# A change to a kernel

A Trainium2 kernel in Tile. Each change is traced through the code before it is run; then its result is given, and at the end why.

## The inputs

From the reference program:

~~~python
D_MODEL = 1024
BATCH = 1
SEQ = 1024
DEPTH = 1
MLA_HEADS = 8
QK_NOPE = 64
QK_ROPE = 32
V_HEAD = 64
Q_LORA = 256
KV_LORA = 128
ROPE_THETA = 10000.0
Q_BLOCK = 128
MLA_WIDTH = MLA_HEADS * V_HEAD
RWKV_HEADS = 8
RWKV_HEAD = 64
RWKV_WIDTH = RWKV_HEADS * RWKV_HEAD
DECAY_LORA = 64
A_LORA = 64
GATE_LORA = 128
GN_EPS = 64e-5
N_BRANCHES = 2
MIX_WIDTH = MLA_WIDTH + RWKV_WIDTH
FFN_HIDDEN = 2816
CONV_WIDTH = 3
NORM_EPS = 1e-6
MLA_COLS = Q_LORA + KV_LORA + QK_ROPE
RWKV_COLS = 3 * RWKV_WIDTH + A_LORA + 2 * DECAY_LORA + 2 * GATE_LORA
GATE_COLS = N_BRANCHES * D_MODEL
IN_COLS = MLA_COLS + RWKV_COLS + GATE_COLS
kernel_name = "hybrid_mla_rwkv7_gated_encoder"
~~~

The reference program's inputs, by name, type and shape:

~~~text
x: float32 [1, 1024, 1024]
positions: int32 [1, 1024]
norm_mix_g: float32 [1, 1024]
w_in: float32 [1, 1024, 4448]
b_gate: float32 [1, 2, 1024]
q_a_norm_g: float32 [1, 256]
kv_a_norm_g: float32 [1, 128]
w_uq: float32 [1, 256, 768]
w_ukv: float32 [1, 128, 1024]
qn_norm_g: float32 [1, 64]
qr_norm_g: float32 [1, 32]
kn_norm_g: float32 [1, 64]
kr_norm_g: float32 [1, 32]
shift_mu: float32 [1, 2, 1984]
w0: float32 [1, 2, 512]
w2: float32 [1, 2, 64, 512]
a0: float32 [1, 512]
a2: float32 [1, 64, 512]
g2: float32 [1, 2, 128, 512]
k_k: float32 [1, 512]
k_a: float32 [1, 512]
r_k: float32 [1, 8, 64]
ln_x_g: float32 [1, 512]
ln_x_b: float32 [1, 512]
w_o: float32 [1, 1024, 1024]
w_merge: float32 [1, 1024, 1024]
norm_ffn_g: float32 [1, 1024]
w_ffn_gate: float32 [1, 1024, 2816]
w_ffn_up: float32 [1, 1024, 2816]
ffn_conv_w: float32 [1, 3, 2816]
ffn_conv_b: float32 [1, 2816]
w_ffn_down: float32 [1, 2816, 1024]
~~~

## The kernel

This version passes the check below. Parts that the changes do not touch are left out, as marked.

~~~python
import math
from contextlib import ExitStack
import numpy as np
import concourse.bass as bass
import concourse.tile as tile
from concourse import mybir
from concourse._compat import with_exitstack
F32 = mybir.dt.float32
R = mybir.dt.float32r
I32 = mybir.dt.int32
AF = mybir.ActivationFunctionType
ALU = mybir.AluOpType
AX_X = mybir.AxisListType.X
PSUM = bass.MemoryType.PSUM
DRAM = bass.MemoryType.DRAM
D = 1024
T = 1024
FFN = 2816
NF = FFN // 128
NCH = 16
C = 64
NPAIR = 4
DECAY = math.exp(-0.5)
# ... lines 24 to 37 stand in the diff
    ("gq1", 1), ("gq2", 1), ("gkr", 1), ("w0f", 4), ("w0b", 4), ("a0", 4), ("kk", 4), ("ka", 4), ("rk", 4),
    ("lng", 4), ("lnb", 4), ("gffn", 8), ("cw0", NF), ("cw1", NF), ("cw2", NF), ("cb", NF),
)
VOFF = {}
_o = 0
for _n, _w in VSPEC:
    VOFF[_n] = _o
    _o += _w
NVEC = _o
T_CQ, T_CKV, T_L1, T_L2, T_GF, T_GB, T_RKV, T_GATE = 0, 2, 3, 4, 5, 6, 7, 19
NT_IN = 35
@with_exitstack
def block_kernel(ctx: ExitStack, tc: tile.TileContext, a):
    nc = tc.nc
    V, S, G = nc.vector, nc.scalar, nc.gpsimd
    mult, add, sub = ALU.mult, ALU.add, ALU.subtract
    H = (slice(0, 64), slice(64, 128))
    NOSYNC = mybir.DependencyInfo(mybir.DependencyClass.NoSync, mybir.DependencyReason.DATA)
    def pool(name, bufs=1, side="left", space=bass.MemoryType.SB):
        return tc.tile_pool(name=name, bufs=bufs, side=side, space=space, reuse_waits="tile")
    def psum(name, bufs=1, side="left"):
        return tc.tile_pool(name=name, bufs=bufs, side=side, space=PSUM, reuse_waits="tile")
    cp = ctx.enter_context(pool("cp"))
    dr = ctx.enter_context(tc.tile_pool(name="dr", bufs=1, space=DRAM))
    SETS = {AF.Exp: "natural_log_exp_and_others", AF.Ln: "natural_log_exp_and_others", AF.Sigmoid: "sigmoid_and_others",
            AF.Tanh: "sigmoid_and_others", AF.Sin: "trig_and_small", AF.Silu: "silu_and_others"}
    cur = {"set": None, "load": None, "group": []}
    def act(out, in_, func, **kw):
        name = SETS.get(func)
        if name is None:
            return S.activation(out, in_, func, **kw)
        if name != cur["set"]:
            ld = S.preload_act_table_set(name)
            for g in cur["group"]:
                tc.add_manual_dep(ld.ins, g.ins.name, NOSYNC, reason="table set order")
            if cur["load"] is not None and not cur["group"]:
                tc.add_manual_dep(ld.ins, cur["load"].ins.name, NOSYNC, reason="table set order")
            cur.update(set=name, load=ld, group=[])
        i = S.activation(out, in_, func, **kw)
        tc.add_manual_dep(i.ins, cur["load"].ins.name, NOSYNC, reason="table set order")
        cur["group"].append(i)
        return i
    cst = cp.tile([128, NCONST], F32, name="cst")
    nc.sync.dma_start(cst, a["consts"])
    vec = cp.tile([128, NVEC], F32, name="vec")
    nc.sync.dma_start(vec, a["vecs"])
    ident = cst[:, C_ID:C_ID + 128]
    b64 = cst[:, C_B64:C_B64 + 128]
    ones = cst[:, C_ONE:C_ONE + 128]
    ctr = cst[:, C_CTR:C_CTR + 128]
    b16 = cst[:, C_B16:C_B16 + 128]
    eps = cst[:, C_EPS:C_EPS + 1]
    gneps = cst[:, C_GNE:C_GNE + 1]
    kkb = cst[:, C_KKB:C_KKB + 1]
    def vc(name, i=0, rows=slice(0, 128)):
        o = VOFF[name] + i
        return vec[rows, o:o + 1]
    def dt(name, shape):
        return dr.tile(shape, F32, name=name)
    d_gate = [dt(f"d_gate{j}", [128, T]) for j in range(16)]
    d_gl = [dt(f"d_gl{d}", [128, T]) for d in range(2)]
    d_rw = {q: [dt(f"d_{q}{p}", [128, T]) for p in range(NPAIR)]
            for q in ("r", "k", "v", "kk", "nb", "s0", "s1", "bo")}
    d_qh = [dt(f"d_qh{h}", [96, T]) for h in range(8)]
    d_ql = [dt(f"d_ql{h}", [96, T]) for h in range(8)]
    d_kh = [dt(f"d_kh{h}", [64, T]) for h in range(8)]
    d_kl = [dt(f"d_kl{h}", [64, T]) for h in range(8)]
    d_krh = dt("d_krh", [32, T])
    d_krl = dt("d_krl", [32, T])
    d_vh = dt("d_vh", [4, 128, 8, 128])
    d_vl = dt("d_vl", [4, 128, 8, 128])
    d_oa = [dt(f"d_oa{p}", [128, T]) for p in range(NPAIR)]
    d_ob = [dt(f"d_ob{p}", [128, T]) for p in range(NPAIR)]
    def halves(n=T):
        return [slice(i, i + 512) for i in range(0, n, 512)]
    def split(x, hi, lo, eng=None):
        S.copy(hi, x)
        (eng or G).tensor_tensor(out=lo, in0=x, in1=hi.bitcast(F32), op=sub)
    wpool = {}
    def wload(src, n, tag="w"):
        wp = wpool[0]
        raw = wp.tile([128, n], F32, tag="wraw", name=f"{tag}raw")
        nc.sync.dma_start(raw, src)
        hi = wp.tile([128, n], R, tag="whi", name=f"{tag}hi")
        lo = wp.tile([128, n], R, tag="wlo", name=f"{tag}lo")
        split(raw, hi, lo)
        return hi, lo
    def mm3(ps, wh, wl, xs, first=True, last=True):
        n = len(xs)
        for k, (xh, xl) in enumerate(xs):
            ws = slice(k * 128, (k + 1) * 128)
            for hs in halves():
                nc.tensor.matmul(ps[:, hs], wh[:, ws], xh[:, hs], start=(first and k == 0), stop=False)
                nc.tensor.matmul(ps[:, hs], wh[:, ws], xl[:, hs], start=False, stop=False)
            for hs in halves():
                nc.tensor.matmul(ps[:, hs], wl[:, ws], xh[:, hs], start=False, stop=(last and k == n - 1))
    def mm32(ps, w, x, first=True, last=True):
        for hs in halves():
            nc.tensor.matmul(ps[:, hs], w, x[:, hs], start=first, stop=last)
    def rsqrt_(out, ss, scale, bias):
        act(out, ss, AF.Ln, scale=scale, bias=bias)
# ... lines 139 to 145 stand in the diff
    for d in range(2):
        G.memset(TTt[d], 0.0)
    saR = ExitStack()
    psA = saR.enter_context(psum("psA", 2, "right"))
    hp = saR.enter_context(pool("hp", side="right"))
    hh = hp.tile([128, 8, T], R, name="hh")
    hl = hp.tile([128, 8, T], R, name="hl")
    wpool[0] = saR.enter_context(pool("wpa", 2, side="right"))
    def big():
        return psA.tile([128, T], F32, tag="b2", name="b2")
    saL = ExitStack()
    psm = saL.enter_context(psum("psm", 2))
    def mid():
        return psm.tile([128, T], F32, tag="m2", name="m2")
    with pool("xp") as xp:
        xt = xp.tile([128, 8, T], F32, name="xt")
        ss = mid()
        for k in range(8):
            nc.sync.dma_start(xt[:, k, :], a["xT"][k * 128:(k + 1) * 128, :])
            sq = xp.tile([128, T], F32, tag="xsq", name="xsq", bufs=2)
            S.activation(sq, xt[:, k, :], AF.Square)
            mm32(ss, ones, sq, k == 0, k == 7)
        rstd = xp.tile([128, T], F32, name="rstd")
        rsqrt_(rstd, ss, 1.0 / D, eps)
        for k in range(8):
            xn = xp.tile([128, T], F32, tag="xn", name="xn", bufs=2)
            V.scalar_tensor_tensor(out=xn, in0=xt[:, k, :], scalar=vc("gmix", k), in1=rstd, op0=mult, op1=mult)
# ... lines 173 to 175 left out
    tp = saL.enter_context(pool("tp", 3))
    c0 = ap_.tile([128, 16], F32, name="c0")
    om, on = VOFF["mp"], VOFF["mn"]
    V.tensor_tensor(out=c0, in0=vec[:, om:om + 16], in1=vec[:, on:on + 16], op=add)
    V.tensor_scalar(c0, c0, -1.0, 1.0, op0=mult, op1=add)
    ka1 = ap_.tile([128, 4], F32, name="ka1")
    oka = VOFF["ka"]
    V.tensor_scalar(ka1, vec[:, oka:oka + 4], -1.0, 1.0, op0=mult, op1=add)
    gqs = ap_.tile([128, 3], F32, name="gqs")
    for i, n in enumerate(("gqn", "gq1", "gq2")):
        V.tensor_scalar(gqs[:, i:i + 1], vc(n), 1.0 / math.sqrt(96.0), None, op0=mult)
    def tt(n, bufs=None, tag="tp"):
        return tp.tile([128, T], F32, tag=tag, name=n, bufs=bufs)
    def inproj(j):
        wh, wl = wload(a["w_in"][j], 1024)
        ps = big()
        mm3(ps, wh, wl, hx)
        return ps
    def shift(ps, i, out):
        S.activation(out, ps, AF.Identity, scale=c0[:, i:i + 1])
        V.scalar_tensor_tensor(out=out[:, 1:], in0=ps[:, :-1], scalar=vc("mp", i), in1=out[:, 1:], op0=mult, op1=add)
        V.scalar_tensor_tensor(out=out[:, :-1], in0=ps[:, 1:], scalar=vc("mn", i), in1=out[:, :-1], op0=mult, op1=add)
    def normed(tiles, wts, gains, n, outs):
        ssq = mid()
        for i, t in enumerate(tiles):
            sq = tt("sq")
            S.activation(sq, t, AF.Square)
            mm32(ssq, wts, sq, i == 0, i == len(tiles) - 1)
        rs = tt("rs")
        rsqrt_(rs, ssq, 1.0 / n, eps)
        for t, g, o in zip(tiles, gains, outs):
            V.scalar_tensor_tensor(out=o, in0=t, scalar=g, in1=rs, op0=mult, op1=mult)
    cosT = ap_.tile([128, T], F32, name="cosT")
    sinT = ap_.tile([128, T], F32, name="sinT")
    def rotary_tables():
        posi = tp.tile([128, T], I32, tag="tp", name="posi")
# ... lines 212 to 216 left out
        for dst, off, fin in ((sinT, 0.0, 0.0), (cosT, 0.25, 0.5 * math.pi)):
# ... lines 218 to 220 left out
            src = ang
            rest = 2 * math.pi
            for bits in (8, 8, 8, 24):
# ... lines 224 to 230 left out
                src = dst
# ... lines 232 to 241 left out
        ps = inproj(T_CQ + i)
# ... lines 243 to 245 left out
    ps = inproj(T_CKV)
# ... lines 247 to 263 left out
    def key_rope():
        kro = slice(64, 128)
        sq = tt("sqk")
        S.activation(sq[kro, :], l2[kro, :], AF.Square)
        ssq = mid()
        for hs in halves():
            nc.tensor.matmul(ssq[kro, hs], cst[kro, C_ONE:C_ONE + 64], sq[kro, hs], start=True, stop=True)
        rs = tt("rsk")
        rsqrt_(rs[kro, :], ssq[kro, :], 1.0 / 32, eps[kro])
        kr = tt("kr")
        V.scalar_tensor_tensor(out=kr[kro, :], in0=l2[kro, :], scalar=vc("gkr", 0, kro), in1=rs[kro, :], op0=mult, op1=mult)
        A_, B_ = slice(64, 96), slice(96, 128)
        ka, kb = tt("ka", 2, "hi"), tt("kb", 2, "lo")
        V.tensor_tensor(out=ka[A_, :], in0=kr[A_, :], in1=cosT[A_, :], op=mult)
        V.tensor_tensor(out=kb[A_, :], in0=kr[B_, :], in1=sinT[B_, :], op=mult)
        V.tensor_tensor(out=ka[A_, :], in0=ka[A_, :], in1=kb[A_, :], op=sub)
        V.tensor_tensor(out=ka[B_, :], in0=kr[B_, :], in1=cosT[B_, :], op=mult)
        V.tensor_tensor(out=kb[B_, :], in0=kr[A_, :], in1=sinT[A_, :], op=mult)
        V.tensor_tensor(out=ka[B_, :], in0=ka[B_, :], in1=kb[B_, :], op=add)
        krh = tp.tile([128, T], R, tag="tp", name="krh")
        krl = tp.tile([128, T], R, tag="tp", name="krl")
        split(ka[kro, :], krh[kro, :], krl[kro, :], V)
        for dst, src in ((d_krh, krh), (d_krl, krl)):
# ... lines 287 to 301 left out
        ps = mid()
# ... lines 303 to 306 left out
        ps = mid()
# ... lines 308 to 318 left out
    def mla_rope():
        qs = []
# ... lines 321 to 336 left out
    def mla_v():
        wh, wl = wload(a["w_uv"], 512)
        for kt in range(0, 8, 2):
            ps = mid()
            for j in range(2):
                ks = slice((kt + j) * 128, (kt + j + 1) * 128)
                o = ps[:, j * 512:(j + 1) * 512]
                nc.tensor.matmul(o, ckh[:, ks], wh, start=True, stop=False)
                nc.tensor.matmul(o, ckl[:, ks], wh, start=False, stop=False)
                nc.tensor.matmul(o, ckh[:, ks], wl, start=False, stop=True)
            hi = tp.tile([128, T], R, tag="hi", name="vhi", bufs=2)
            lo = tp.tile([128, T], R, tag="lo", name="vlo", bufs=2)
            S.copy(hi, ps)
            V.tensor_tensor(out=lo, in0=ps, in1=hi.bitcast(F32), op=sub)
            for dst, src in ((d_vh, hi), (d_vl, lo)):
                for j in range(2):
                    nc.sync.dma_start(dst[:, :, kt + j, :].rearrange("a p c -> p a c"),
                                      src[:, j * 512:(j + 1) * 512].bitcast(F32).rearrange("p (a c) -> p a c", a=4))
    def rw_in(p):
        rt, kt, vt = tt("rt", 1, "rt"), tt("kt", 1, "kt"), tt("vt", 1, "vt")
        shift(inproj(T_RKV + 3 * p), 4 + p, rt)
        nc.sync.dma_start(d_rw["r"][p], rt)
        shift(inproj(T_RKV + 3 * p + 1), 8 + p, kt)
        shift(inproj(T_RKV + 3 * p + 2), 12 + p, vt)
        nc.sync.dma_start(d_rw["v"][p], vt)
        return rt, kt, vt
    def rw_prep(p, rt, kt, vt):
        cs = slice(p * 128, (p + 1) * 128)
        at = tt("at", 1, "at")
        for dst, wt, src, bias, key in (
            (at, a2w[0:64, cs], l1[0:64, :], vc("a0", p), None),
            (None, a2w[64:128, cs], l1[64:128, :], vc("w0f", p), "s0"),
            (None, w2b[:, cs], l2[0:64, :], vc("w0b", p), "s1"),
        ):
            ps = mid()
            mm32(ps, wt, src)
            if dst is None:
                dst = tt("sg")
            act(dst, ps, AF.Sigmoid, bias=bias)
            if key:
                nc.sync.dma_start(d_rw[key][p], dst)
        sq = tt("sq")
        S.activation(sq, kt, AF.Square, scale=vc("kk", p))
        ssq = mid()
        mm32(ssq, b64, sq)
        nr = tt("nr")
        V.tensor_scalar(nr, ssq, 1e-24, None, op0=ALU.max)
        act(nr, nr, AF.Ln, scale=float(2.0 ** KK_SHIFT))
        act(nr, nr, AF.Exp, scale=-0.5, bias=kkb)
        kk = tt("kk")
        V.scalar_tensor_tensor(out=kk, in0=kt, scalar=vc("kk", p), in1=nr, op0=mult, op1=mult)
        nc.sync.dma_start(d_rw["kk"][p], kk)
        nb = tt("nb")
        V.scalar_tensor_tensor(out=nb, in0=at, scalar=-1.0, in1=kk, op0=mult, op1=mult)
        nc.sync.dma_start(d_rw["nb"][p], nb)
        kf = tt("kf")
        S.activation(kf, at, AF.Identity, scale=vc("ka", p), bias=ka1[:, p:p + 1])
        G.tensor_tensor(out=kf, in0=kf, in1=kt, op=mult)
        nc.sync.dma_start(d_rw["k"][p], kf)
        rk = tt("rk")
        V.scalar_tensor_tensor(out=rk, in0=rt, scalar=vc("rk", p), in1=kf, op0=mult, op1=mult)
        bs = mid()
        mm32(bs, b64, rk)
        bo = tt("bo")
        V.tensor_tensor(out=bo, in0=bs, in1=vt, op=mult)
        nc.sync.dma_start(d_rw["bo"][p], bo)
# ... lines 403 to 411 stand in the diff
        if p == 0:
            mla_v()
# ... lines 414 to 419 stand in the diff
        act(gl, gl, AF.Sigmoid)
        nc.sync.dma_start(d_gl[d], gl)
    saL.close()
    sb = ExitStack()
    pw = sb.enter_context(psum("pw"))
    wk = sb.enter_context(pool("wk"))
    def v3(t):
        return t.rearrange("p (c t) -> p c t", t=C)
# ... lines 428 to 470 stand in the diff
                p3 = ps.rearrange("p (c t) -> p c t", t=128)
                for c in range(4):
                    for hs in H:
                        nc.tensor.matmul(p3[hs, c, :], BK[hs, c0_ + c, 64 * j:64 * j + 64], AX[hs, c0_ + c, :],
                                         start=True, stop=True)
                cc = slice(c0_, c0_ + 4)
                if j == 0:
                    V.tensor_tensor(out=NM[:, cc, :], in0=p3[:, :, 0:64], in1=mo[:, :, 0:64], op=mult)
                    V.tensor_tensor(out=QB[:, cc, :], in0=p3[:, :, 64:128], in1=mo[:, :, 64:128], op=mult)
# ... lines 480 to 494 stand in the diff
            p3 = ps.rearrange("p (c t) -> p c t", t=128)
            for c in range(4):
                for j in range(2):
                    for hs in H:
# ... lines 499 to 670 stand in the diff
            oat[0] = at.tile([128, T], F32, tag="oa", name="oa")
            for dst, src in ((vh, d_vh), (vl, d_vl)):
# ... lines 673 to 699 stand in the diff
            po = pv.tile([128, 512], F32, tag="pv", name="po")
# ... lines 701 to 713 stand in the diff
                nc.tensor.matmul(po, vl[:, kt, vs], ph, start=False, stop=(kt == 7))
            rc = at.tile([128, 512], F32, tag="rc", name="rc")
# ... lines 716 to 730 stand in the diff
    wpool[0] = ctx.enter_context(pool("wpc", 2))
    def big4():
        return psc.tile([128, T], F32, tag="b4", name="b4")
    xp2 = ctx.enter_context(pool("xp2"))
    x2 = xp2.tile([128, 8, T], F32, name="x2")
    for j in range(8):
        nc.sync.dma_start(x2[:, j, :], a["xT"][j * 128:(j + 1) * 128, :])
    with ExitStack() as sc2:
        op = sc2.enter_context(pool("op", side="right"))
        oh = op.tile([128, 8, T], R, name="oh")
        ol = op.tile([128, 8, T], R, name="ol")
        yp = sc2.enter_context(pool("yp", side="right"))
        yh = yp.tile([128, 8, T], R, name="yh")
        yl = yp.tile([128, 8, T], R, name="yl")
        for i in range(8):
            t = yp.tile([128, T], F32, tag="gt0", name="ld")
            nc.sync.dma_start(t, (d_oa + d_ob)[i])
            split(t, oh[:, i, :], ol[:, i, :], V)
        for j in range(8):
            acc = []
            for br in range(2):
# ... lines 752 to 754 left out
                gt = yp.tile([128, T], F32, tag=f"gt{br}", name=f"gt{br}")
                nc.sync.dma_start(gt, d_gate[8 * br + j])
                act(gt, gt, AF.Sigmoid)
                V.tensor_tensor(out=gt, in0=ps, in1=gt, op=mult)
                acc.append(gt)
            V.tensor_tensor(out=acc[0], in0=acc[0], in1=acc[1], op=add)
            split(acc[0], yh[:, j, :], yl[:, j, :], V)
        for j in range(8):
# ... lines 763 to 765 left out
            V.tensor_tensor(out=x2[:, j, :], in0=ps, in1=x2[:, j, :], op=add)
    h2p = ctx.enter_context(pool("h2p", side="right"))
    h2h = h2p.tile([128, 8, T], R, name="h2h")
    h2l = h2p.tile([128, 8, T], R, name="h2l")
    fp = ctx.enter_context(pool("fp", side="right"))
    ss = big4()
    for k in range(8):
        sq = fp.tile([128, T], F32, tag="f0", name="sq2", bufs=2)
        S.activation(sq, x2[:, k, :], AF.Square)
        mm32(ss, ones, sq, k == 0, k == 7)
    rs = fp.tile([128, T], F32, tag="f1", name="rs2", bufs=2)
    rsqrt_(rs, ss, 1.0 / D, eps)
    for k in range(8):
        xn = fp.tile([128, T], F32, tag="f0", name="xn2", bufs=2)
        V.scalar_tensor_tensor(out=xn, in0=x2[:, k, :], scalar=vc("gffn", k), in1=rs, op0=mult, op1=mult)
        split(xn, h2h[:, k, :], h2l[:, k, :], V)
    h2x = [(h2h[:, k, :], h2l[:, k, :]) for k in range(8)]
    sh = fp.tile([128, 6, T], R, name="sh")
    sl = fp.tile([128, 6, T], R, name="sl")
    for gi, (f0, f1) in enumerate(GROUPS):
        for f in range(f0, f1):
# ... lines 787 to 793 left out
            S.activation(cv, pg, AF.Identity, scale=vc("cw1", f), bias=vc("cb", f))
            V.scalar_tensor_tensor(out=cv[:, 1:], in0=pg[:, :-1], scalar=vc("cw0", f), in1=cv[:, 1:], op0=mult, op1=add)
            V.scalar_tensor_tensor(out=cv[:, :-1], in0=pg[:, 1:], scalar=vc("cw2", f), in1=cv[:, :-1], op0=mult, op1=add)
            sg = fp.tile([128, T], F32, tag="f1", name="sg2", bufs=2)
            act(sg, cv, AF.Silu)
            V.tensor_tensor(out=sg, in0=pu, in1=sg, op=mult)
            split(sg, sh[:, f - f0, :], sl[:, f - f0, :], V)
        n = f1 - f0
        for j in range(8):
            wh, wl = wload(a["w_fd"][j, :, f0 * 128:f1 * 128], n * 128)
            ps = big4()
            mm3(ps, wh, wl, [(sh[:, k, :], sl[:, k, :]) for k in range(n)])
            V.tensor_tensor(out=x2[:, j, :], in0=ps, in1=x2[:, j, :], op=add)
            if gi == len(GROUPS) - 1:
                nc.sync.dma_start(a["outT"][j * 128:(j + 1) * 128, :], x2[:, j, :])
def _consts():
    c = np.zeros((128, NCONST), np.float32)
    p = np.arange(128)
    c[:, C_ID:C_ID + 128] = np.eye(128)
    c[:, C_B64:C_B64 + 128] = p[:, None] // 64 == p[None, :] // 64
    c[:, C_ONE:C_ONE + 128] = 1.0
    c[:, C_CTR:C_CTR + 128] = np.eye(128) - (p[:, None] // 64 == p[None, :] // 64) / 64.0
    c[:, C_B16:C_B16 + 128] = p[:, None] // 16 == p[None, :] // 16
# ... lines 817 to 828 stand in the diff
    c[:, C_EPS] = EPS
    c[:, C_GNE] = GN_EPS
    c[:, C_KKB] = 0.5 * KK_SHIFT * math.log(2.0)
    return c
def _tiles(w):
    k, n = w.shape
    return np.ascontiguousarray(w.reshape(k // 128, 128, n // 128, 128).transpose(2, 1, 0, 3).reshape(n // 128, 128, k))
def _cols(v):
    return np.asarray(v).reshape(-1, 128).T
def _layout(x):
    g = {k: np.asarray(v) for k, v in x.items()}
    f = np.float32
    w = g["w_in"][0]
    z16 = np.zeros((D, 16), f)
# ... lines 843 to 849 left out
    win = _tiles(np.concatenate(blocks, 1))
    uq = g["w_uq"][0].reshape(256, 8, 96)
    uq = np.concatenate([uq[:, :, 0:64].reshape(256, 512), uq[:, :, 64:80].reshape(256, 128), uq[:, :, 80:96].reshape(256, 128)], 1)
    ukv = g["w_ukv"][0].reshape(128, 8, 128)
    z = np.zeros(64, f)
    mu = g["shift_mu"][0]
    def sh(m):
        l2 = np.concatenate([m[1664:1728], z])
        t = [m[1536:1664], l2, m[1728:1856], m[1856:1984]]
        return np.stack(t + [m[i * 128:(i + 1) * 128] for i in range(12)], 1)
    kr = g["kr_norm_g"][0]
    z16v = np.zeros(16, f)
    vals = {
        "gmix": _cols(g["norm_mix_g"][0]), "bgate": _cols(g["b_gate"][0].reshape(-1)), "mp": sh(mu[0]), "mn": sh(mu[1]),
        "gqa": _cols(g["q_a_norm_g"][0]), "gkva": _cols(g["kv_a_norm_g"][0]),
        "gqn": _cols(np.tile(g["qn_norm_g"][0], 2)), "gkn": _cols(np.tile(g["kn_norm_g"][0], 2)),
        "gq1": _cols(np.tile(g["qr_norm_g"][0][:16], 8)), "gq2": _cols(np.tile(g["qr_norm_g"][0][16:], 8)),
        "gkr": _cols(np.concatenate([z, kr[:16], z16v, kr[16:], z16v])),
        "w0f": _cols(g["w0"][0, 0]), "w0b": _cols(g["w0"][0, 1]), "a0": _cols(g["a0"][0]), "kk": _cols(g["k_k"][0]),
        "ka": _cols(g["k_a"][0]), "rk": _cols(g["r_k"][0].reshape(-1)), "lng": _cols(g["ln_x_g"][0]),
        "lnb": _cols(g["ln_x_b"][0]), "gffn": _cols(g["norm_ffn_g"][0]), "cw0": _cols(g["ffn_conv_w"][0, 0]),
        "cw1": _cols(g["ffn_conv_w"][0, 1]), "cw2": _cols(g["ffn_conv_w"][0, 2]), "cb": _cols(g["ffn_conv_b"][0]),
    }
    vecs = np.concatenate([vals[n] for n, _ in VSPEC], 1)
    return {
        "xT": g["x"][0].T, "pos": g["positions"].astype(np.int32), "consts": _consts(), "vecs": vecs,
        "w_in": win, "w_uq": _tiles(uq), "w_uk": _tiles(ukv[:, :, 0:64].reshape(128, 512)),
        "w_uv": ukv[:, :, 64:128].reshape(128, 512),
        "w_l1": np.concatenate([g["a2"][0], g["w2"][0, 0]], 0), "w_l2": g["w2"][0, 1],
        "g2": g["g2"][0].transpose(1, 0, 2),
# ... lines 880 to 882 left out
def kernel(**inputs):
    import concourse.bacc as bacc
    from concourse.bass_utils import run_bass_kernel_spmd
    arrays = {k: np.ascontiguousarray(v) for k, v in _layout(inputs).items()}
# ... lines 887 to 893 left out
~~~

## The check

Each version is built for the chip and then run in the instruction-level simulator with its race detector on. The run must end, and the outputs must be finite and agree with the reference within bounds. A version can fail by a data race, a semaphore race, a deadlock, NaN or inf, wrong values, a read of memory that it has not written, or a refusal by the build. The simulator fills memory that was never written with NaN and refuses most reads of bytes that still belong to an earlier tile. Tile gives a tile its slot at its first write; tiles of one tag take their slots in the order in which the code first writes them, while other ready work may be reordered; a deadlock over slots is found when the kernel is built.

## Change 1, to the kernel above

~~~diff
--- before.py
+++ after.py
@@ -24,14 +24,15 @@
 GN_EPS = 64e-5
 EPS = 1e-6
 GROUPS = ((0, 6), (6, 12), (12, 17), (17, 22))
-C_ID, C_B64, C_ONE, C_CTR, C_B16, C_MF, C_MB, C_TI = 0, 128, 256, 384, 512, 640, 768, 896
-C_FREQ = 1408
-C_EPS = 1409
-C_GNE = 1410
-C_KKB = 1411
-NCONST = 1412
+C_ID, C_B64, C_ONE, C_CTR, C_B16, C_MF, C_TI = 0, 128, 256, 384, 512, 640, 768
+C_FREQ = 1280
+C_EPS = 1281
+C_GNE = 1282
+C_KKB = 1283
+NCONST = 1284
 KK_SHIFT = 22
 SC_BUFS = 2
+NG_A = 8
 CT_BUFS = 2
 VSPEC = (
     ("gmix", 8), ("bgate", 16), ("mp", 16), ("mn", 16), ("gqa", 2), ("gkva", 1), ("gqn", 1), ("gkn", 1),
@@ -139,7 +140,7 @@
         act(out, out, AF.Exp, scale=-0.5)
     scb_ = ExitStack()
     cbp = scb_.enter_context(pool("cbp"))
-    smask = cbp.tile([128, T], F32, name="smask")
+    smask = cbp.tile([128, 512], F32, name="smask")
     G.memset(smask, 1.0)
     G.memset(smask.rearrange("p (c t) -> p c t", t=C)[:, :, 0:1], 0.0)
     TTt = [cbp.tile([128, NCH, C], F32, name=f"TT{d}") for d in range(2)]
@@ -403,9 +404,10 @@
     def gates(j0, j1, gp):
         for j in range(j0, j1):
             ps = inproj(T_GATE + j)
-            gt = gp.tile([128, T], F32, tag="gt", name="gt")
-            S.activation(gt, ps, AF.Identity, bias=vc("bgate", j))
-            nc.sync.dma_start(d_gate[j], gt)
+            for hs in halves():
+                gt = gp.tile([128, 512], F32, tag="gt", name="gt", bufs=1)
+                S.activation(gt, ps[:, hs], AF.Identity, bias=vc("bgate", j))
+                nc.sync.dma_start(d_gate[j][:, hs], gt)
     for p in range(NPAIR):
         rkv = rw_in(p)
         rw_prep(p, *rkv)
@@ -414,6 +416,7 @@
         if p == 1:
             mla_rope()
         mla_nope(p)
+        gates(p * NG_A // 4, (p + 1) * NG_A // 4, tp)
     for d in range(2):
         gl = tt("gl")
         shift(inproj(T_GF + d), 2 + d, gl)
@@ -428,43 +431,46 @@
     def scb():
         return pw.tile([128, 512], F32, tag="sc", name="sc", bufs=SC_BUFS)
     def ctb():
-        return pw.tile([128, C], F32, tag="ct", name="ct", bufs=CT_BUFS)
+        return pw.tile([128, 2, C], F32, tag="ct", name="ct", bufs=CT_BUFS)
     def gnb():
         return pw.tile([128, 512], F32, tag="ct", name="gn", bufs=CT_BUFS)
-    def ld(src):
-        t = wk.tile([128, T], F32, tag="ld", name="ld", bufs=3)
-        nc.sync.dma_start(t, src)
-        return t
-    st_ = {}
-    def unit(p, d, own):
-        order = list(range(NCH)) if d == 0 else list(range(NCH - 1, -1, -1))
-        mk = cst[:, (C_MF, C_MB)[d]:(C_MF, C_MB)[d] + 128]
-        sg = ld(d_rw[f"s{d}"][p])
-        if d == 0:
-            V.tensor_tensor_scan(sg, smask, sg, 0.0, mult, add)
-        else:
-            V.tensor_tensor_scan(sg[:, ::-1], smask, sg[:, ::-1], 0.0, mult, add)
+    HT = (slice(0, 512), slice(512, 1024))
+    DS = (slice(0, 8), slice(8, 16))
+    mk = cst[:, C_MF:C_MF + 128]
+    mo = mk[:, None, :].to_broadcast([128, 4, 128])
+    state = {}
+    def prep(p, w, own):
+        def ld(src):
+            t = wk.tile([128, T], F32, tag="ld", name="ld", bufs=3)
+            nc.sync.dma_start(t, src)
+            return t
+        def dirs(t):
+            return v3(t[:, HT[w]]), v3(t[:, HT[1 - w]][:, ::-1])
+        sg = wk.tile([128, T], F32, tag="ld", name="sg", bufs=3)
+        for d in range(2):
+            hs = HT[w ^ d]
+            nc.sync.dma_start(sg[:, hs], d_rw[f"s{d}"][p][:, hs])
+        for d in range(2):
+            t = sg[:, HT[w]] if d == 0 else sg[:, HT[1 - w]][:, ::-1]
+            V.tensor_tensor_scan(t, smask, t, 0.0, mult, add)
         Pp = wk.tile([128, NCH, C + 1], F32, tag="Pp", name="Pp")
         iP = wk.tile([128, NCH, C], F32, tag="iP", name="iP")
-        if d == 0:
-            pin, pex, edge, last = Pp[:, :, 1:65], Pp[:, :, 0:64], Pp[:, :, 0:1], Pp[:, :, 64:65]
-        else:
-            pin, pex, edge, last = Pp[:, :, 0:64], Pp[:, :, 1:65], Pp[:, :, 64:65], Pp[:, :, 0:1]
-        G.memset(edge, 1.0)
-        act(pin, v3(sg), AF.Exp, scale=-DECAY)
-        act(iP, v3(sg), AF.Exp, scale=DECAY)
+        pin, pex, last = Pp[:, :, 1:65], Pp[:, :, 0:64], Pp[:, :, 64:65]
+        G.memset(Pp[:, :, 0:1], 1.0)
+        for d, t in enumerate(dirs(sg)):
+            act(pin[:, DS[d]], t, AF.Exp, scale=-DECAY)
+            act(iP[:, DS[d]], t, AF.Exp, scale=DECAY)
         pcs = wk.tile([128, NCH], F32, tag="pcs", name="pcs", bufs=2)
         V.tensor_copy(pcs[:, :, None], last)
         AX = own.tile([128, NCH, 128], F32, tag="AX", name="AX")
         BK = wk.tile([128, NCH, 128], F32, tag="BK", name="BK")
-        V.tensor_tensor(out=AX[:, :, 0:64], in0=v3(ld(d_rw["kk"][p])), in1=pex, op=mult)
-        G.tensor_tensor(out=BK[:, :, 0:64], in0=v3(ld(d_rw["nb"][p])), in1=iP, op=mult)
-        V.tensor_tensor(out=AX[:, :, 64:128], in0=v3(ld(d_rw["r"][p])), in1=pin, op=mult)
-        G.tensor_tensor(out=BK[:, :, 64:128], in0=v3(ld(d_rw["k"][p])), in1=iP, op=mult)
+        for key, eng, dst, f in (("kk", V, AX[:, :, 0:64], pex), ("nb", G, BK[:, :, 0:64], iP),
+                                 ("r", V, AX[:, :, 64:128], pin), ("k", G, BK[:, :, 64:128], iP)):
+            for d, t in enumerate(dirs(ld(d_rw[key][p]))):
+                eng.tensor_tensor(out=dst[:, DS[d]], in0=t, in1=f[:, DS[d]], op=mult)
         NM = wk.tile([128, NCH, C], F32, tag="NM", name="NM")
         QB = own.tile([128, NCH, C], F32, tag="QB", name="QB")
         AK = own.tile([128, NCH, 128], F32, tag="AK", name="AK")
-        mo = mk[:, None, :].to_broadcast([128, 4, 128])
         for j in range(2):
             for c0_ in range(0, NCH, 4):
                 ps = scb()
@@ -480,15 +486,15 @@
                 else:
                     V.tensor_tensor(out=AK[:, cc, :], in0=p3, in1=mo, op=mult)
             if j == 0:
-                dn = dr.tile([128, NCH, C], F32, tag="dn", name="dn", bufs=2)
-                nc.sync.dma_start(dn, NM)
+                dn = dr.tile([2, 2, NCH, 32, 32], F32, tag="dn", name="dn", bufs=2)
+                for h in range(2):
+                    for b in range(2):
+                        r0 = h * 64 + b * 32
+                        nc.sync.dma_start(dn[h, b].rearrange("c s t -> s c t"), NM[r0:r0 + 32, :, b * 32:b * 32 + 32])
                 IN = wk.tile([128, 32, 32], F32, tag="IN", name="IN")
-                for par in range(2):
-                    for h in range(2):
-                        for b in range(2):
-                            i0 = par * 64 + (h * 2 + b) * 16
-                            r0 = h * 64 + b * 32
-                            nc.sync.dma_start(IN[i0:i0 + 16], dn[r0:r0 + 32, :, b * 32:b * 32 + 32].rearrange("s c t -> c s t"))
+                for i in range(4):
+                    nc.sync.dma_start(IN[32 * i:32 * i + 32], dn[i // 2, i % 2][None].to_broadcast([2, NCH, 32, 32]))
+        G.tensor_tensor(out=BK, in0=BK, in1=pcs[:, :, None].to_broadcast([128, NCH, 128]), op=mult)
         BT = own.tile([128, NCH, 128], F32, tag="BT", name="BT")
         for c0_ in range(0, NCH, 4):
             ps = scb()
@@ -499,172 +505,191 @@
                         nc.tensor.matmul(p3[hs, c, 64 * j:64 * j + 64], BK[hs, c0_ + c, 64 * j:64 * j + 64], ident[hs, hs],
                                          start=True, stop=True)
             S.copy(BT[:, c0_:c0_ + 4, :], p3)
-        if d == 0:
-            V2 = wk.tile([128, NCH, C], F32, tag="V2", name="V2")
-            vt = ld(d_rw["v"][p])
-            for c0_ in (0, 8):
-                ps = scb()
-                p3 = ps.rearrange("p (c t) -> p c t", t=C)
-                for c in range(8):
-                    for hs in H:
-                        nc.tensor.matmul(p3[hs, c, :], vt[:, (c0_ + c) * 64:(c0_ + c + 1) * 64], ctr[:, hs], start=True, stop=True)
-                S.copy(V2[:, c0_:c0_ + 8, :], p3)
-            st_["V2"] = V2
-        V2 = st_["V2"]
+        V2 = own.tile([128, NCH, C], F32, tag="V2", name="V2")
+        vt = ld(d_rw["v"][p])
+        vr = wk.tile([128, 512], F32, tag="tm", name="vr")
+        G.tensor_copy(vr, vt[:, HT[1 - w]][:, ::-1])
+        for d, src in enumerate((vt[:, HT[w]], vr)):
+            ps = scb()
+            p3 = ps.rearrange("p (c t) -> p c t", t=C)
+            for c in range(8):
+                for hs in H:
+                    nc.tensor.matmul(p3[hs, c, :], src[:, c * 64:(c + 1) * 64], ctr[:, hs], start=True, stop=True)
+            S.copy(V2[:, DS[d], :], p3)
         Ti = wk.tile([128, 32, 16], F32, tag="Ti", name="Ti")
-        V.tensor_copy(Ti, cst[:, C_TI:C_TI + 512].rearrange("p (t j) -> p t j", j=16))
-        steps = range(0, 31) if d == 0 else range(31, 0, -1)
-        for s in steps:
-            tsl = slice(s + 1, 32) if d == 0 else slice(0, s)
-            jsl = slice(0, s // 2 + 1) if d == 0 else slice(s // 2, 16)
-            nt, nj = tsl.stop - tsl.start, jsl.stop - jsl.start
+        G.tensor_copy(Ti, cst[:, C_TI:C_TI + 512].rearrange("p (t j) -> p t j", j=16))
+        for s in range(31):
+            nt, nj = 31 - s, s // 2 + 1
             tm = wk.tile([128, 32, 16], F32, tag="tm", name="tm")
-            V.tensor_tensor(out=tm[:, 0:nt, 0:nj], in0=IN[:, s, tsl][:, :, None].to_broadcast([128, nt, nj]),
-                            in1=Ti[:, s, jsl][:, None, :].to_broadcast([128, nt, nj]), op=mult)
-            V.tensor_tensor(out=Ti[:, tsl, jsl], in0=Ti[:, tsl, jsl], in1=tm[:, 0:nt, 0:nj], op=add)
+            V.tensor_tensor(out=tm[:, 0:nt, 0:nj], in0=IN[:, s, s + 1:32][:, :, None].to_broadcast([128, nt, nj]),
+                            in1=Ti[:, s, 0:nj][:, None, :].to_broadcast([128, nt, nj]), op=mult)
+            V.tensor_tensor(out=Ti[:, s + 1:32, 0:nj], in0=Ti[:, s + 1:32, 0:nj], in1=tm[:, 0:nt, 0:nj], op=add)
         Tq = wk.tile([128, 16, 32], F32, tag="tm", name="Tq")
         S.copy(Tq, Ti.rearrange("p t j -> p j t"))
-        dT = dr.tile([2, 2, 16, 2, NCH, 32], F32, tag="dT", name="dT", bufs=2)
-        dU = dr.tile([2, 2, 32, NCH, 16], F32, tag="dU", name="dU", bufs=2)
-        b0 = 0 if d == 0 else 1
-        for par in range(2):
-            for h in range(2):
-                for b in range(2):
-                    i0 = par * 64 + (h * 2 + b) * 16
-                    nc.sync.dma_start(dT[h, b, :, par, :, :].rearrange("j c t -> c j t"), Tq[i0:i0 + 16])
-                    if b == b0:
-                        nc.sync.dma_start(dU[h, par].rearrange("t c j -> c t j"), Ti[i0:i0 + 16])
-        TT = TTt[d]
+        dT = dr.tile([2, 2, 16, 2 * NCH, 32], F32, tag="dT", name="dT", bufs=2)
+        dU = dr.tile([2, 32, 2 * NCH, 16], F32, tag="dU", name="dU", bufs=2)
+        for h in range(2):
+            for b in range(2):
+                i0 = (h * 2 + b) * 32
+                nc.sync.dma_start(dT[h, b].rearrange("j q t -> q j t"), Tq[i0:i0 + 32])
+                if b == 0:
+                    nc.sync.dma_start(dU[h].rearrange("t q j -> q t j"), Ti[i0:i0 + 32])
+        TT = TTt[state.setdefault("n", 0) % 2]
+        state["n"] += 1
         U = wk.tile([128, 2, NCH, 16], F32, tag="U", name="U")
         for h in range(2):
             for b in range(2):
                 r0 = h * 64 + b * 32
-                nc.sync.dma_start(TT[r0:r0 + 32, :, b * 32:b * 32 + 32], dT[h, b].rearrange("j q c t -> (j q) c t"))
-            r0 = h * 64 + b0 * 32
-            nc.sync.dma_start(U[r0:r0 + 32], dU[h].rearrange("q t c j -> t q c j"))
-        ra, rb = (0, 32) if d == 0 else (32, 0)
+                nc.sync.dma_start(TT[r0:r0 + 32, :, b * 32:b * 32 + 32],
+                                  dT[h, b].rearrange("j (q c) t -> (j q) c t", q=2))
+            nc.sync.dma_start(U[h * 64:h * 64 + 32].rearrange("p q c j -> p (q c) j"), dU[h])
         Y = wk.tile([128, NCH, 32], F32, tag="tm", name="Y")
         ps = scb()
         p3 = ps.rearrange("p (c q j) -> p c q j", q=2, j=16)
         for c in range(NCH):
             for h in range(2):
-                ia, ib = slice(h * 64 + ra, h * 64 + ra + 32), slice(h * 64 + rb, h * 64 + rb + 32)
-                nc.tensor.matmul(p3[ib, c], NM[ia, c, rb:rb + 32], U[ia, :, c, :], start=True, stop=True)
+                ia, ib = slice(h * 64, h * 64 + 32), slice(h * 64 + 32, h * 64 + 64)
+                nc.tensor.matmul(p3[ib, c], NM[ia, c, 32:64], U[ia, :, c, :], start=True, stop=True)
         for h in range(2):
-            ib = slice(h * 64 + rb, h * 64 + rb + 32)
+            ib = slice(h * 64 + 32, h * 64 + 64)
             for q in range(2):
                 (S.copy if q else V.tensor_copy)(Y[ib].rearrange("p c (j q) -> p c j q", q=2)[:, :, :, q], p3[ib, :, q, :])
         ps = scb()
         p3 = ps.rearrange("p (c t) -> p c t", t=32)
         for c in range(NCH):
             for h in range(2):
-                ia, ib = slice(h * 64 + ra, h * 64 + ra + 32), slice(h * 64 + rb, h * 64 + rb + 32)
-                nc.tensor.matmul(p3[ia, c], Y[ib, c, :], TT[ib, c, rb:rb + 32], start=True, stop=True)
+                ia, ib = slice(h * 64, h * 64 + 32), slice(h * 64 + 32, h * 64 + 64)
+                nc.tensor.matmul(p3[ia, c], Y[ib, c, :], TT[ib, c, 32:64], start=True, stop=True)
         for h in range(2):
-            ia = slice(h * 64 + ra, h * 64 + ra + 32)
-            (S.copy if h else V.tensor_copy)(TT[ia, :, rb:rb + 32], p3[ia])
-        osb = {}
+            ia = slice(h * 64, h * 64 + 32)
+            (S.copy if h else V.tensor_copy)(TT[ia, :, 32:64], p3[ia])
+        return dict(AX=AX, QB=QB, AK=AK, BT=BT, V2=V2, TT=TT, pcs=pcs)
+    def chain(p, w, q):
+        AX, QB, AK, BT, V2, TT, pcs = (q[n] for n in ("AX", "QB", "AK", "BT", "V2", "TT", "pcs"))
+        pcv = pcs.rearrange("p (d c) -> p d c", d=2)
+        osb = wk.tile([128, 2, 512], F32, tag="osb", name="osb", bufs=2)
+        Sc = state["S"] if w else None
         o_late = None
-        Sc = None
-        def chunk_out(c, Sp, sa):
+        def each():
+            return [(d, hs) for d in range(2) for hs in H]
+        def chunk_out(i, Sp, sa):
             ct = ctb()
-            for hs in H:
-                nc.tensor.matmul(ct[hs, :], V2[hs, c, :], AK[hs, c, 64:128], start=True, stop=False)
+            for d, hs in each():
+                nc.tensor.matmul(ct[hs, d, :], V2[hs, 8 * d + i, :], AK[hs, 8 * d + i, 64:128], start=(d == 0), stop=False)
             if Sp is not None:
-                for hs in H:
-                    nc.tensor.matmul(ct[hs, :], Sp[hs, :], AX[hs, c, 64:128], start=False, stop=False)
-            for hs in H:
-                nc.tensor.matmul(ct[hs, :], sa[hs, :], QB[hs, c, :], start=False, stop=True)
-            i = c // 8
-            if i not in osb:
-                osb[i] = wk.tile([128, 512], F32, tag="osb", name="osb", bufs=3)
-            S.copy(osb[i][:, (c % 8) * 64:(c % 8 + 1) * 64], ct)
-        for st, c in enumerate(order):
-            fin = st == NCH - 1
+                for d, hs in each():
+                    nc.tensor.matmul(ct[hs, d, :], Sp[hs, d, :], AX[hs, 8 * d + i, 64:128], start=False, stop=False)
+            for d, hs in each():
+                nc.tensor.matmul(ct[hs, d, :], sa[hs, d, :], QB[hs, 8 * d + i, :], start=False, stop=(d == 1))
+            S.copy(osb[:, :, i * 64:(i + 1) * 64], ct)
+        for i in range(8):
+            fin = w == 1 and i == 7
+            first = Sc is None
             ct = ctb()
-            for hs in H:
-                nc.tensor.matmul(ct[hs, :], AK[hs, c, 0:64], V2[hs, c, :], start=True, stop=(st == 0))
-            if st:
-                for hs in H:
-                    nc.tensor.matmul(ct[hs, :], AX[hs, c, 0:64], Sc[hs, :], start=False, stop=True)
-            rh = wk.tile([128, C], F32, tag="rh", name="rh", bufs=2)
+            for d, hs in each():
+                nc.tensor.matmul(ct[hs, d, :], AK[hs, 8 * d + i, 0:64], V2[hs, 8 * d + i, :], start=(d == 0), stop=(first and d == 1))
+            if not first:
+                for d, hs in each():
+                    nc.tensor.matmul(ct[hs, d, :], AX[hs, 8 * d + i, 0:64], Sc[hs, d, :], start=False, stop=(d == 1))
+            rh = wk.tile([128, 2, C], F32, tag="rh", name="rh", bufs=2)
             S.copy(rh, ct)
-            if st:
+            if o_late is not None:
                 chunk_out(*o_late)
-            if st and not fin:
-                sm = wk.tile([128, C], F32, tag="sm", name="sm", bufs=2)
-                V.tensor_scalar(sm, Sc, pcs[:, c:c + 1], None, op0=mult)
+            if not first and not fin:
+                sm = wk.tile([128, 2, C], F32, tag="sm", name="sm", bufs=2)
+                V.tensor_tensor(out=sm, in0=Sc, in1=pcv[:, :, i:i + 1].to_broadcast([128, 2, C]), op=mult)
             ct = ctb()
-            for hs in H:
-                nc.tensor.matmul(ct[hs, :], TT[hs, c, :], rh[hs, :], start=True, stop=True)
-            sa = wk.tile([128, C], F32, tag="sa", name="sa", bufs=3)
+            for d, hs in each():
+                nc.tensor.matmul(ct[hs, d, :], TT[hs, 8 * d + i, :], rh[hs, d, :], start=True, stop=True)
+            sa = wk.tile([128, 2, C], F32, tag="sa", name="sa", bufs=3)
             V.tensor_copy(sa, ct)
             Sp = Sc
             if not fin:
                 ct = ctb()
-                for hs in H:
-                    nc.tensor.matmul(ct[hs, :], BT[hs, c, 64:128], V2[hs, c, :], start=True, stop=False)
-                for hs in H:
-                    nc.tensor.matmul(ct[hs, :], BT[hs, c, 0:64], sa[hs, :], start=False, stop=True)
-                Sc = wk.tile([128, C], F32, tag="Sc", name="Sc", bufs=4)
-                if st == 0:
-                    V.tensor_scalar(Sc, ct, pcs[:, c:c + 1], None, op0=mult)
+                for d, hs in each():
+                    nc.tensor.matmul(ct[hs, d, :], BT[hs, 8 * d + i, 64:128], V2[hs, 8 * d + i, :], start=(d == 0), stop=False)
+                for d, hs in each():
+                    nc.tensor.matmul(ct[hs, d, :], BT[hs, 8 * d + i, 0:64], sa[hs, d, :], start=False, stop=(d == 1))
+                Sc = wk.tile([128, 2, C], F32, tag="Sc", name="Sc", bufs=3)
+                if first:
+                    V.tensor_copy(Sc, ct)
                 else:
-                    V.scalar_tensor_tensor(out=Sc, in0=ct, scalar=pcs[:, c:c + 1], in1=sm, op0=mult, op1=add)
-            o_late = (c, Sp, sa)
+                    V.tensor_tensor(out=Sc, in0=ct, in1=sm, op=add)
+            o_late = (i, Sp, sa)
         chunk_out(*o_late)
-        g2 = wk.tile([128, 128], F32, tag="g2", name="g2")
-        nc.sync.dma_start(g2, a["g2"][:, d, p * 128:(p + 1) * 128])
-        if d == 0:
-            st_["ob"] = wk.tile([128, T], F32, tag="ob", name="ob")
-        ob = st_["ob"]
-        for i in ((0, 1) if d == 0 else (1, 0)):
-            hs = slice(i * 512, (i + 1) * 512)
+        state["S"] = Sc
+        if w == 0:
+            state["ob"] = wk.tile([128, T], F32, tag="ob", name="ob")
+        ob = state["ob"]
+        for d in range(2):
+            hs = HT[w ^ d]
+            g2 = wk.tile([128, 128], F32, tag="g2", name="g2")
+            nc.sync.dma_start(g2, a["g2"][:, d, p * 128:(p + 1) * 128])
             bo = wk.tile([128, 512], F32, tag="gbo", name="gbo")
             nc.sync.dma_start(bo, d_rw["bo"][p][:, hs])
             gl = wk.tile([128, 512], F32, tag="ggl", name="ggl")
             nc.sync.dma_start(gl, d_gl[d][:, hs])
             sq = wk.tile([128, 512], F32, tag="gy", name="gsq", bufs=2)
-            S.activation(sq, osb[i], AF.Square)
+            S.activation(sq, osb[:, d, :], AF.Square)
             ps = gnb()
             nc.tensor.matmul(ps, b64, sq, start=True, stop=True)
             rs = wk.tile([128, 512], F32, tag="grs", name="grs")
             rsqrt_(rs, ps, 1.0 / 64, gneps)
+            V.scalar_tensor_tensor(out=rs, in0=osb[:, d, :], scalar=vc("lng", p), in1=rs, op0=mult, op1=mult)
             y = wk.tile([128, 512], F32, tag="gy", name="gy", bufs=2)
-            V.scalar_tensor_tensor(out=y, in0=osb[i], scalar=vc("lng", p), in1=rs, op0=mult, op1=mult)
-            V.scalar_tensor_tensor(out=y, in0=y, scalar=vc("lnb", p), in1=bo, op0=add, op1=add)
+            V.scalar_tensor_tensor(out=y, in0=rs if d == 0 else rs[:, ::-1], scalar=vc("lnb", p), in1=bo, op0=add, op1=add)
             pg = gnb()
             nc.tensor.matmul(pg, g2, gl, start=True, stop=True)
-            if d == 0:
+            if w == 0:
                 V.tensor_tensor(out=ob[:, hs], in0=pg, in1=y, op=mult)
             else:
                 V.tensor_tensor(out=y, in0=pg, in1=y, op=mult)
                 G.tensor_tensor(out=ob[:, hs], in0=ob[:, hs], in1=y, op=add)
-        if d == 1:
+        if w == 1:
             nc.sync.dma_start(d_ob[p], ob)
     wk0 = sb.enter_context(pool("wk0"))
     with pool("gp", 1, side="right") as gp:
-        unit(0, 0, wk0)
-        gates(0, 8, gp)
-        unit(0, 1, wk0)
-        gates(8, 16, gp)
+        q0 = prep(0, 0, wk0)
+        gates(NG_A, 16, gp)
     saR.close()
     pv = sb.enter_context(psum("pv", 1, "right"))
     wk1 = sb.enter_context(pool("wk1", side="right"))
     at = sb.enter_context(pool("at", side="right"))
-    qT = [(at.tile([128, T], R, name=f"qh{i}"), at.tile([128, T], R, name=f"ql{i}")) for i in range(1)]
-    kT = [(at.tile([128, T], R, name=f"kh{i}"), at.tile([128, T], R, name=f"kl{i}")) for i in range(1)]
     va = [(at.tile([128, 8, 192], R, name=f"vh{i}"), at.tile([128, 8, 192], R, name=f"vl{i}")) for i in range(1)]
-    for kh, kl in kT:
+    qk = [(at.tile([128, T], R, name=f"qh{i}"), at.tile([128, T], R, name=f"kh{i}")) for i in range(2)]
+    qkl = at.tile([96, T], R, name="ql"), at.tile([96, T], R, name="kl")
+    for qh, kh in qk:
         nc.sync.dma_start(kh[64:96, :].bitcast(F32), d_krh)
-        nc.sync.dma_start(kl[64:96, :].bitcast(F32), d_krl)
-        V.tensor_scalar(kh[96:97, :], smask[0:1, :], 0.0, 1.0, op0=mult, op1=add)
+        for hs in halves():
+            V.tensor_scalar(kh[96:97, hs], smask[0:1, :], 0.0, 1.0, op0=mult, op1=add)
+    nc.sync.dma_start(qkl[1][64:96, :].bitcast(F32), d_krl)
     for vh, vl in va:
-        z = smask.rearrange("p (c t) -> p c t", t=128)[:, :, 0:64]
-        V.tensor_scalar(vh[:, :, 64:128], z, 0.0, 1.0, op0=mult, op1=add)
-        V.tensor_scalar(vl[:, :, 64:128], z, 0.0, None, op0=mult)
+        for i in range(2):
+            z = smask[:, 0:256].rearrange("p (c t) -> p c t", t=64)
+            V.tensor_scalar(vh[:, 4 * i:4 * i + 4, 64:128], z, 0.0, 1.0, op0=mult, op1=add)
+            V.tensor_scalar(vl[:, 4 * i:4 * i + 4, 64:128], z, 0.0, None, op0=mult)
+    def maxima(h):
+        qh, kh = qk[h % 2]
+        nc.sync.dma_start(qh[0:96, :].bitcast(F32), d_qh[h])
+        nc.sync.dma_start(kh[0:64, :].bitcast(F32), d_kh[h])
+        mx2 = at.tile([128, 8, 2], F32, tag="mx2", name="mx2", bufs=2)
+        for qt in range(8):
+            for i2, hs in enumerate(halves()):
+                ps = pv.tile([128, 512], F32, tag="st", name="mxp", bufs=3)
+                nc.tensor.matmul(ps, qh[0:96, qt * 128:(qt + 1) * 128], kh[0:96, hs], start=True, stop=True)
+                V.tensor_reduce(out=mx2[:, qt, i2:i2 + 1], in_=ps, axis=AX_X, op=ALU.max)
+                yield
+        mx = at.tile([128, 8], F32, tag="mx", name="mx", bufs=2)
+        V.tensor_tensor(out=mx, in0=mx2[:, :, 0], in1=mx2[:, :, 1], op=ALU.max)
+        pm = pv.tile([128, 512], F32, tag="st", name="pm", bufs=3)
+        nc.tensor.transpose(pm[0:8, 0:128], mx, ident)
+        mr = at.tile([8, 128], R, tag="mr", name="mr", bufs=2)
+        S.activation(mr, pm[0:8, 0:128], AF.Copy, scale=-1.0)
+        dm = dr.tile([8, 128], F32, tag="dm", name="dm", bufs=2)
+        nc.sync.dma_start(dm, mr.bitcast(F32))
+        nc.sync.dma_start(qh[96:97, :].bitcast(F32), dm.rearrange("a b -> (a b)")[None, :])
     oat = {}
-    def attn_head(h):
+    def attn_head(h, nxt):
         p, i = h // 2, h % 2
         vh, vl = va[p % len(va)]
         if i == 0:
@@ -673,27 +698,10 @@
                 for q in range(2):
                     nc.sync.dma_start(dst[:, :, 128 * q:128 * q + 64].bitcast(F32), src[p, :, :, 64 * q:64 * q + 64])
         oa = oat[0]
-        qh, ql = qT[h % len(qT)]
-        kh, kl = kT[h % len(kT)]
-        nc.sync.dma_start(qh[0:96, :].bitcast(F32), d_qh[h])
-        nc.sync.dma_start(ql[0:96, :].bitcast(F32), d_ql[h])
-        nc.sync.dma_start(kh[0:64, :].bitcast(F32), d_kh[h])
+        qh, kh = qk[h % 2]
+        ql, kl = qkl
+        nc.sync.dma_start(ql.bitcast(F32), d_ql[h])
         nc.sync.dma_start(kl[0:64, :].bitcast(F32), d_kl[h])
-        mx2 = at.tile([128, 8, 2], F32, tag="mx2", name="mx2")
-        for qt in range(8):
-            for i2, hs in enumerate(halves()):
-                ps = pv.tile([128, 512], F32, tag="st", name="mxp", bufs=3)
-                nc.tensor.matmul(ps, qh[0:96, qt * 128:(qt + 1) * 128], kh[0:96, hs], start=True, stop=True)
-                V.tensor_reduce(out=mx2[:, qt, i2:i2 + 1], in_=ps, axis=AX_X, op=ALU.max)
-        mx = at.tile([128, 8], F32, tag="mx", name="mx")
-        V.tensor_tensor(out=mx, in0=mx2[:, :, 0], in1=mx2[:, :, 1], op=ALU.max)
-        pm = pv.tile([128, 512], F32, tag="pv", name="pm")
-        nc.tensor.transpose(pm[0:8, 0:128], mx, ident)
-        mr = at.tile([8, 128], R, tag="mr", name="mr")
-        S.activation(mr, pm[0:8, 0:128], AF.Copy, scale=-1.0)
-        dm = dr.tile([8, 128], F32, tag="dm", name="dm", bufs=2)
-        nc.sync.dma_start(dm, mr.bitcast(F32))
-        nc.sync.dma_start(qh[96:97, :].bitcast(F32), dm.rearrange("a b -> (a b)")[None, :])
         own, oth = H[i], H[1 - i]
         vs = slice(64 * i, 64 * i + 128)
         for qs in halves():
@@ -701,13 +709,14 @@
             for kt in range(8):
                 ks = slice(kt * 128, (kt + 1) * 128)
                 ps = pv.tile([128, 512], F32, tag="st", name="st", bufs=3)
-                nc.tensor.matmul(ps, kh[0:97, ks], qh[0:97, qs], start=True, stop=False)
+                nc.tensor.matmul(ps, kh[0:97, ks], qh[0:97, qs], start=(d == 0), stop=False)
                 nc.tensor.matmul(ps, kh[0:96, ks], ql[0:96, qs], start=False, stop=False)
                 nc.tensor.matmul(ps, kl[0:96, ks], qh[0:96, qs], start=False, stop=True)
                 pe = at.tile([128, 512], F32, tag="pe", name="pe", bufs=2)
                 act(pe, ps, AF.Exp)
-                ph = at.tile([128, 512], R, tag="ph", name="ph", bufs=3)
-                pl = at.tile([128, 512], R, tag="pl", name="pl", bufs=3)
+                next(nxt, None)
+                ph = at.tile([128, 512], R, tag="ph", name="ph", bufs=2)
+                pl = at.tile([128, 512], R, tag="pl", name="pl", bufs=2)
                 split(pe, ph, pl)
                 nc.tensor.matmul(po, vh[:, kt, vs], ph, start=(kt == 0), stop=False)
                 nc.tensor.matmul(po, vh[:, kt, vs], pl, start=False, stop=False)
@@ -716,15 +725,18 @@
             act(rc[own, :], po[oth, :], AF.Ln)
             act(rc[own, :], rc[own, :], AF.Exp, scale=-1.0)
             V.tensor_tensor(out=oa[own, qs], in0=po[own, :], in1=rc[own, :], op=mult)
+        for _ in nxt:
+            pass
         if i == 1:
             nc.sync.dma_start(d_oa[p], oa)
-    h = 0
-    for u in range(2, 8):
-        unit(u // 2, u % 2, (wk1, wk0)[u % 2])
-        n = 2 if u < 4 else 1
-        for _ in range(n):
-            attn_head(h)
-            h += 1
+    for _ in maxima(0):
+        pass
+    units = [(p, w) for p in range(NPAIR) for w in range(2)]
+    for u, (p, w) in enumerate(units):
+        nq = prep(*units[u + 1], (wk0, wk1)[(u + 1) % 2]) if u < 7 else None
+        chain(p, w, q0)
+        q0 = nq
+        attn_head(u, maxima(u + 1) if u < 7 else iter(()))
     sb.close()
     scb_.close()
     psc = ctx.enter_context(psum("psc", 4))
@@ -817,12 +829,10 @@
     s, t = p[:, None] % 64, np.arange(64)[None, :]
     c[:, C_MF:C_MF + 64] = s < t
     c[:, C_MF + 64:C_MF + 128] = s <= t
-    c[:, C_MB:C_MB + 64] = s > t
-    c[:, C_MB + 64:C_MB + 128] = s >= t
-    ti = np.zeros((128, 32, 16), np.float32)
+    ti = np.zeros((4, 2, 16, 32, 16), np.float32)
     for par in range(2):
         for j in range(16):
-            ti[par * 64:par * 64 + 64, 2 * j + par, j] = 1.0
+            ti[:, par, :, 2 * j + par, j] = 1.0
     c[:, C_TI:C_TI + 512] = ti.reshape(128, 512)
     inv = np.float32(10000.0) ** (-np.arange(0, 32, 2, dtype=np.float32) / np.float32(32))
     c[:, C_FREQ] = inv.astype(np.float32)[p % 16]
~~~

### Trace

1. The diff in order, without judgement.
 - Constants: `C_MB` goes, `C_TI` moves to 768, `NCONST` becomes 1284, and `NG_A = 8` is new.
 - `smask` shrinks to [128, 512].
 - `gates` works by half rows through one [128, 512] `gt` buffer. Gates 0..7 are issued in the pair loop from `tp`.
 - `ctb` becomes [128, 2, 64] F32.
 - `unit(p, d)` is split into `prep(p, w)` and `chain(p, w)`, where a window holds 8 forward and 8 reversed backward chunks.
 - `dn`, `dT`, `dU` and `IN` change layout. BK is scaled by `pcs`, and `V2` moves to the own pool.
 - `Sc`, `sa`, `rh`, `sm` and `osb` become two-direction tiles.
 - Attention: `qk` is double, `qkl` is single, and `maxima` is a generator whose PSUM tiles use the `st` tag. The first score matmul now has `start=(d == 0)`.
 - The driver runs prep of u+1, chain of u, then head u. The host builds `ti` by 32-partition blocks.

2. Constants. C_MF covers 640..767. C_TI covers 768..1279. FREQ, EPS, GNE and KKB take 1280..1283, and NCONST is 1284. No printed line still reads `C_MB`. This closes.

3. Does the half-size mask cut the scan correctly? `smask` has zeros at columns 0, 64, ..., 448. Each scan spans 512 columns: forward HT[w], and HT[1-w] reversed. For w=0, d=0 loads `s0` from 0..511 and d=1 loads `s1` from 512..1023; both halves of `sg` are written before they are read. In w=1 they swap. The slice [:, ::-1] makes scan chunks begin at 1023, 959 and so on, aligned with 64. This closes.

4. Gates. `inproj(T_GATE + j)` yields a [128, 1024] PSUM tile. Two activations read columns 0..511 and 512..1023 and two DMAs write the matching halves of `d_gate[j]`. The pair loop covers 0..2, 2..4, 4..6 and 6..8, and `gates(NG_A, 16, gp)` covers 8..15. All 16 are written before the late reads, and `gp` is used before `saR.close()`. This closes.

5. `dn` to `IN`. `dn[h, b]` is [c, s, t], from NM rows h*64+b*32. `IN` rows 32i..32i+31 receive a broadcast over q of 16 chunks, so partition = 32i + 16q + c. Host `ti` has shape (4, 2, 16, 32, 16), and `ti[:, par, :, 2*j+par, j]` gives the same partition order. The source repeats in that DMA, and the Trainium skill's "DMA: Bandwidth & Descriptors" allows a repeated source. This closes.

6. The triangular loop. s=0: nt=31, nj=1. s=15: nt=16, nj=8. s=30: nt=1, nj=16. At s the live column indices are 2j+par ≤ s, so j ≤ s//2, matching nj. `Tq` goes to `dT[h, b]` with q index 16q+c, and the return view `(j q) c t` restores column 2j+q. `dU[h]` has order t, (q c), j, and `U` reads it so. This closes.

7. Order of BK scaling. NM, QB and AK read BK before the GpSimd multiply by `pcs`; the transposes follow it. The state is then `Sc*pcs + BT*...`, the same algebra as the old product by `pcs` after the sum. For the first chunk `V.tensor_copy(Sc, ct)` is consistent. This closes.

8. Two groups in one bank in `ctb`. The order is (0,H0), (0,H1), (1,H0), (1,H1). H0 is quadrants 0-1 and H1 is quadrants 2-3. Only d=0 starts, clearing the bits of its own quadrants; d=1 columns 64..127 then find clear bits and overwrite. The Trainium skill's "PSUM — Partial Sum Buffer" gives exactly this idiom for disjoint columns. In the TT product all four have start=True, but each is a single matmul, so clearing the bits harms no later addition. This closes.

9. Slots in the chain. `Sc` has 3: when i writes the new one, the live ones are its predecessor and possibly the one read by the pending output. `sa` has 3 with two alive. Own tiles alternate wk0 (u even) and wk1 (u odd); prep u+1 writes the pool whose reader was chain u-1, already issued. `pcs` has 2 and `TTt` alternates by `state["n"]`. No cycle appears.

10. The normalisation reversal. `osb[:, 1]` is in reversed order; `y` reads `rs[:, ::-1]` for d=1, while `bo` and `gl` are loaded in natural order for HT[w ^ d]. This agrees. `ob` gets both halves in w=0 and is added to in w=1. This closes.

11. `maxima`. It yields 16 times; head h calls `next` 16 times (2 halves × 8 kt), and `for _ in nxt` finishes the transpose and row-96 DMA. qk[(h+1)%2] is the set that head h does not use. This closes.

12. The score group. Which `d` does `start=(d == 0)` in `attn_head(h, nxt)` read? The parameters are `h` and `nxt`; the printed body binds p, i, vh, vl, dst, src, q, oa, own, oth, vs, qs, kt, ks, `_` and the tiles, never `d`. It is a closure on `block_kernel`. There the loops `for d in range(2)` run over `TTt` and over `gl`; the last leaves d=1. The loops in `prep` and `chain` bind their own local d, and the driver loop binds u, p, w. So no NameError, and the value is 1 for every head.

13. Consequently the three matmuls run with start False, False, False. The `st` tag has 3 banks. `maxima(0)` runs 16 matmuls with start=True on them, then the `pm` transpose, so columns 0..511 have their bits set and hold raw scores of head 0. Head 0, kt=0 adds its scores onto such a bank. Nothing in between clears bits: VectorE reads and ScalarE reads do not change them, by the same PSUM page, which also says a group without a first flag accumulates where the bit is set, silently.

14. By hand for head 0, if the slots pass on in order: st, mxp, st, mxp alternate over three slots, so from the second or third score tile on each takes a bank last used by `mxp` of head 1. A middle trip, kt=4, thus yields score(head 0) − max + raw score(head 1) on a [key, query] tile. Head 7 has an empty iterator, so kt=3 adds on top of the kt=0 scores.

15. Does this become inf? Raw scores come from RMS-normed q and k scaled by 1/sqrt(96), with gains whose size is not computed here, and the −max row keeps each true addend near or below zero. If the raw scores are moderate, the exponentials stay finite and positive, so Ln of the denominator is finite. The weights differ per key, so normalising does not cancel them.

16. Space: `V2` in two own pools, the second qh/kh pair and `osb` grow, while `smask`, `ph`/`pl` and `gt` shrink. The `wk` list is in view but left-out pool lines prevent a complete total.

17. Weighing. The missing start flag holds on every schedule and affects all attention heads. Accumulation might instead be refused as a read of an earlier tile's bytes, since the bank changes tile, but the bit rule makes it an ordinary addition onto finite data. The forecast is wrong attention outputs, finite, beyond the bounds.

Verdict before the run: it gives wrong values (chance of passing: 3 in 100).

### Result

The version read memory that it had not written, or went out of bounds.

~~~text
RuntimeError: Attempt to read data for psum tensor st_4469 (id: 169) accessed memory that's potentially conflicting with
  - mxp_3627 (line 678, id: 113)
~~~

## Trying a fix

Steps 12 and 13 found it: `start=(d == 0)` reads the closure's `d`, which is 1. The message names that add: `st_4469` (id 169) would accumulate onto bytes of `mxp_3627` (line 678, id 113), an earlier tile of tag `st`. The first score matmul must start its group.

~~~diff
--- before.py
+++ after.py
@@ -710,5 +710,5 @@
                 ks = slice(kt * 128, (kt + 1) * 128)
                 ps = pv.tile([128, 512], F32, tag="st", name="st", bufs=3)
-                nc.tensor.matmul(ps, kh[0:97, ks], qh[0:97, qs], start=(d == 0), stop=False)
+                nc.tensor.matmul(ps, kh[0:97, ks], qh[0:97, qs], start=True, stop=False)
                 nc.tensor.matmul(ps, kh[0:96, ks], ql[0:96, qs], start=False, stop=False)
                 nc.tensor.matmul(ps, kl[0:96, ks], qh[0:96, qs], start=False, stop=True)
~~~

With `start=True` the first matmul of every score tile overwrites all 512 columns of its bank, so nothing of `mxp` is read, and the next two matmuls add only to this tile. Tiles, slots and their order stay as they were, so space cannot change. The remaining risk is a fault hidden behind the stop, in the later windows, the reversed backward chunks or the interleaved `maxima`; the trace closed those points, so a pass is likely. Chance of passing: 91 in 100.

The patched version passed the check.

The pass confirms that `start=True` on the first score matmul cures the fault, and that nothing else in the version stops the check; the patched version was not run on a chip. It adds no order and gives up no part of the change: the double `qk`, the interleaved `maxima` and the windows all stay. No other printed line needs the same mend, since `chunk_out` and `chain` bind their own `d`.

## Why change 1 failed

The rule that decides the case is the stated check: most reads of bytes that still belong to an earlier tile are refused, and a matmul that accumulates counts as such a read. Before the change `start=True` made the first score matmul overwrite its bank, whichever tile had held the slot.

By the Trainium skill's "PSUM — Partial Sum Buffer", a matmul without a first flag adds where the bits are set, with no error, so a chip would compute wrong scores (not run).

The trace in hindsight. Steps 12 and 13 found the cause. Step 17 went wrong in how it fails: the accumulation "might instead be refused as a read of an earlier tile's bytes, since the bank changes tile, but the bit rule makes it an ordinary addition onto finite data". That assumed the simulator applies only the chip's bit rule. The check states the refusal, `tag="st"` appears under both `name="mxp"` and `name="st"`, and the read comes before any comparison of outputs.

Step 14's "second or third" can be counted. If the slots pass on in order, with the first tile of `maxima(0)` at position 0, score tiles 17, 19 and 21 follow `mxp` 14, `pm` 16 and `mxp` 18, so only from the third is the earlier tenant head 1's.

Step 13's "columns 0..511 have their bits set" was not shown for the bank of `pm`, whose transpose writes only `pm[0:8, 0:128]`. Step 15's finite outcome rests on magnitudes that nobody computed; it is not run.

To carry over. When a matmul's `start` is changed to an expression, find which scope binds its variable and what value it holds at that point. If the group never starts in a rotating PSUM tag, count back to the slot's last tenant and test the stated tile-ownership check before predicting numbers.
